# A change to a kernel

A Trainium2 kernel in Tile for eight cores. Each change is traced through the code before it is run; then its result is given, and at the end why.

## The inputs

From the reference program:

~~~python
D_MODEL = 1024
BATCH = 1
SEQ = 1024
DEPTH = 2
GRID_W = 64
CTX_LEN = 256
ROPE_BASE = 10000.0
A_HEADS = 4
A_DQK = D_MODEL // (8 * A_HEADS)
A_DV = 2 * A_DQK
A_WIDTH = A_HEADS * A_DV
A_QK = A_HEADS * 2 * A_DQK
Q_BLOCK = 128
B_HEADS = 4
B_DK = D_MODEL // (4 * B_HEADS)
B_DV = D_MODEL // (4 * B_HEADS)
B_WIDTH = B_HEADS * B_DV
B_QK = B_HEADS * B_DK
RET_CHUNK = 128
RET_LOG_GAMMA = tuple(math.log(1.0 - 2.0 ** (-5 - h)) for h in range(B_HEADS))
C_GROUPS = 4
C_WIDTH = D_MODEL // 4
C_GW = C_WIDTH // C_GROUPS
POOL_WINDOWS = (2, 4, 8, 16)
D_WIDTH = D_MODEL // 4
CONV_K = 31
MIX_WIDTH = A_WIDTH + B_WIDTH + C_WIDTH + D_WIDTH
D_FF = ((8 * D_MODEL + 3 * 256 - 1) // (3 * 256)) * 256
COL_SIZES = (A_QK, A_WIDTH, B_QK, B_WIDTH, A_QK, B_QK, B_WIDTH, B_WIDTH, C_WIDTH, 2 * D_WIDTH)
CTX_COLS = A_QK + A_WIDTH + B_QK + B_WIDTH
IN_COLS = sum(COL_SIZES)
kernel_name = 'hybrid_diffusion_parallel_groups'
_drawn_inputs = setup_float32
def setup_float32(seed: int = 0) -> dict:
    key = jax.random.key(0)
    ks = jax.random.split(key, 28)
    L, D = DEPTH, D_MODEL
    def nrm(k, shape, s):
        return jax.random.normal(k, shape, jnp.float32) * s
    def gain(k, shape):
        return 1.0 + 0.1 * jax.random.normal(k, shape, jnp.float32)
    return {
        'x': nrm(ks[0], (BATCH, SEQ, D), 1.0),
        'c': nrm(ks[1], (BATCH, D), 1.0),
        'ctx': nrm(ks[2], (BATCH, CTX_LEN, D), 1.0),
        'c_ctx': nrm(ks[3], (D,), 1.0),
        'w_ada': nrm(ks[4], (L, D, 6 * D), 0.5 * D ** -0.5),
        'b_ada': nrm(ks[5], (L, 6 * D), 0.02),
        'g_pre_mix': gain(ks[6], (L, D)),
        'g_post_mix': gain(ks[7], (L, D)),
        'g_pre_ffn': gain(ks[8], (L, D)),
        'g_post_ffn': gain(ks[9], (L, D)),
        'w_in': nrm(ks[10], (L, D, IN_COLS), D ** -0.5),
        'w_out': nrm(ks[11], (L, MIX_WIDTH, D), MIX_WIDTH ** -0.5),
        'lam_q1': nrm(ks[12], (L, A_DQK), 0.1),
        'lam_k1': nrm(ks[13], (L, A_DQK), 0.1),
        'lam_q2': nrm(ks[14], (L, A_DQK), 0.1),
        'lam_k2': nrm(ks[15], (L, A_DQK), 0.1),
        'g_subln': gain(ks[16], (L, A_DV)),
        'w_pool': nrm(ks[17], (L, C_GROUPS, C_GW, C_GW), C_GW ** -0.5),
        's_pool': 0.5 + 0.1 * jax.random.normal(ks[18], (L, C_WIDTH), jnp.float32),
        'conv_w': nrm(ks[19], (L, CONV_K, 1, D_WIDTH), CONV_K ** -0.5),
        'conv_b': nrm(ks[20], (L, D_WIDTH), 0.02),
        'conv_ln_g': gain(ks[21], (L, D_WIDTH)),
        'conv_ln_b': nrm(ks[22], (L, D_WIDTH), 0.02),
        'w_conv_out': nrm(ks[23], (L, D_WIDTH, D_WIDTH), D_WIDTH ** -0.5),
        'w_ffn_gate': nrm(ks[24], (L, D, D_FF), D ** -0.5),
        'w_ffn_up': nrm(ks[25], (L, D, D_FF), D ** -0.5),
        'w_ffn_down': nrm(ks[26], (L, D_FF, D), D_FF ** -0.5),
    }
def setup_float32(seed=0):
    import zlib
    import numpy as np
    out = dict(_drawn_inputs(seed))
    spreads = {}
    factors = {'lam_q1': 26.857,
     'lam_k1': 5.361,
     'lam_q2': 8.0,
     'lam_k2': 200.0,
     'conv_b': 8.0,
     'conv_ln_g': 2.724,
     'conv_ln_b': 35.899,
     'g_subln': 3.816,
     's_pool': 3.522}
    for name, (base, spread) in spreads.items():
        noise = np.random.default_rng([zlib.crc32(name.encode()), seed]).standard_normal(out[name].shape)
        drawn = base * np.exp(spread * noise) if base else spread * noise
        out[name] = jnp.asarray(drawn.astype(out[name].dtype))
    for name, factor in factors.items():
        out[name] = (out[name] * factor).astype(out[name].dtype)
    return out
def setup_inputs():
    return {k: jnp.asarray(v).astype(jnp.bfloat16) for k, v in setup_float32(0).items()}
~~~

## The kernel

This version passes the check below. Parts that the changes do not touch are left out, as marked.

~~~python
import math
import numpy as np
import concourse.bass as bass
import concourse.tile as tile
from concourse import mybir
F32 = mybir.dt.float32
BF16 = mybir.dt.bfloat16
ALU = mybir.AluOpType
ACTF = mybir.ActivationFunctionType
AX = mybir.AxisListType
RG = [list(range(8))]
P = 128
KT = 8
# ... lines 14 to 25 left out
def _tables():
# ... lines 27 to 41 left out
    for r in range(8):
# ... lines 43 to 54 left out
        if bwd:
            dt = np.where(m >= cc, np.exp(lg * np.maximum(m - cc, 0)), 0.0)
            dq = np.exp(lg * (128.0 - j))
            we = np.exp(lg * j)
        else:
            dt = np.where(cc >= m, np.exp(lg * np.maximum(cc - m, 0)), 0.0)
            dq = np.exp(lg * (j + 1.0))
            we = np.exp(lg * (127.0 - j))
        f[r, :, F_DT:F_DT + 128] = dt * 0.125 / dq[None]
        f[r, :, F_WE + bwd] = we * 0.125
        f[r, :, F_CD] = math.exp(lg * 128)
# ... lines 66 to 94 left out
def kernel(tc: tile.TileContext, ins: dict, outs: list) -> None:
# ... lines 96 to 107 left out
    with ExitStack() as es:
# ... lines 109 to 111 left out
        wk = es.enter_context(tc.tile_pool(name="wk", bufs=1))
        wp = es.enter_context(tc.tile_pool(name="wp", bufs=8))
        ps = es.enter_context(tc.psum_pool(name="ps", bufs=2))
        def psm(shape, dt=F32):
            return ps.tile(shape, dt, name="m", tag="m", bufs=2)
        def pss(shape, dt=F32):
            return ps.tile(shape, dt, name="s", tag="s", bufs=3)
# ... lines 119 to 153 left out
        for nm_, n in (("g_pre_mix", 8), ("g_post_mix", 8), ("g_pre_ffn", 8), ("g_post_ffn", 8),
                       ("conv_b", 2), ("conv_ln_g", 2), ("conv_ln_b", 2), ("s_pool", 2)):
            VOFF[nm_] = (o, n)
            vlist.append((nm_, o, n))
# ... lines 158 to 184 left out
        def mod_mm(w_ap, n, bo, dst):
            pm = psm([2, 512])
# ... lines 187 to 191 left out
        def small_vecs():
            pv = psm([P, 4, 32], BF16)
            for l in range(2):
                for c_ in range(2):
                    T.transpose(pv[:, 2 * l + c_, 0:31], cw_raw[:, l, 128 * c_:128 * c_ + 128], ident[0:31, 0:31])
            V.tensor_scalar(out=cw[:].rearrange("p l c k -> p (l c) k"), in0=pv[:, :, 0:31], scalar1=0.5, scalar2=None, op0=ALU.mult)
# ... lines 198 to 220 left out
        def load_in(l, j0=0, j1=6, gate=None, split=False):
            res = []
            wi = ins["w_in"][l].rearrange("(k p) c -> p k c", p=P)
            for j in range(j0, j1):
# ... lines 225 to 235 left out
                res.append(ap)
# ... lines 237 to 265 left out
        def load_ada(i, gate=None):
# ... lines 267 to 273 left out
            wa1.append((ap, n, o))
# ... lines 275 to 305 left out
        def mod2_piece(h):
            ap, n, bo = wa1[0]
            if h == 0:
                mbox["pm"] = psm([2, 512])
# ... lines 310 to 328 left out
        def vt_vecs():
            pv = psm([P, 1024], BF16)
            T.transpose(pv[:, 0:16], vrow[:], ident[0:16, 0:16])
            V.tensor_copy(out=vt[:, 0:16], in_=pv[:, 0:16])
        def vt_vecs2():
            pv = psm([P, 1024], BF16)
            T.transpose(pv[:, 0:64], vrow2[:], ident[0:64, 0:64])
            V.tensor_copy(out=vt[:, 16:80], in_=pv[:, 0:64])
# ... lines 337 to 340 left out
        def lam_vecs():
# ... lines 342 to 347 left out
            V.tensor_tensor(out=nlam[:], in0=lsum[:, 1, :], in1=lsum[:, 0, :], op=ALU.subtract)
            for l in range(2):
                li = 0.8 - 0.6 * math.exp(-0.3 * l)
                V.tensor_scalar(out=nlam[:, l:l + 1], in0=nlam[:, l:l + 1], scalar1=-li, scalar2=None, op0=ALU.add)
                V.tensor_scalar(out=gsub[:, l, :], in0=gsr[:, l, :], scalar1=1.0 - li, scalar2=None, op0=ALU.mult)
        hT = per.tile([P, KT, 160], F32, name="hT")
        pxs = [pss([P, 4, P], BF16) for _ in range(2)]
        for k in range(KT):
            T.transpose(pxs[k // 4][:, k % 4, :], x_sb[:, 128 * k:128 * k + 128], ident[:])
        pc_ = psm([P, KT, TC], BF16)
        for k in range(KT):
            T.transpose(pc_[:, k, :], c_sb[:, 128 * k:128 * k + 128], ident[0:TC, 0:TC])
        for half in range(2):
            V.tensor_copy(out=hT[:, 4 * half:4 * half + 4, 0:TL], in_=pxs[half][:])
        S.copy(out=hT[:, :, TL:160], in_=pc_[:])
        diag_pieces[2]()
        mv = per.tile([P, 2, 48, 2], F32, name="mv")
        def mod_T():
            pm = pss([P, 2, 16])
            for v in range(2):
                T.transpose(pm[:, v, :], mall0[:, v, :], identf[0:16, 0:16])
                V.tensor_copy(out=mv[:, 0, 0:16, v], in_=pm[:, v, :])
        amod = per.tile([P, 2, 2, KT, 2], F32, name="amod")
        gmod = per.tile([P, 2, 2, KT, 2], F32, name="gmod")
        def mk_a(l, which):
            cvec = mv[:, l, 8 + 24 * which:16 + 24 * which, :]
            V.tensor_scalar(out=amod[:, l, which], in0=cvec, scalar1=1.0, scalar2=None, op0=ALU.add)
            g_ = vcol(("g_pre_mix", "g_pre_ffn")[which], l, 0, 8).unsqueeze(2).to_broadcast([P, KT, 2])
            V.tensor_tensor(out=amod[:, l, which], in0=amod[:, l, which], in1=g_, op=ALU.mult)
        def mk_g(l, which):
            gv = mv[:, l, 16 + 24 * which:24 + 24 * which, :]
            g_ = vcol(("g_post_mix", "g_post_ffn")[which], l, 0, 8).unsqueeze(2).to_broadcast([P, KT, 2])
            V.tensor_tensor(out=gmod[:, l, which], in0=gv, in1=g_, op=ALU.mult)
        def mv_prep0():
            pm1 = pss([P, 2, 32])
            for v in range(2):
                T.transpose(pm1[:, v, :], mch0[:, v, :], identf[0:32, 0:32])
            V.tensor_copy(out=mv[:, 0, 16:48, :].rearrange("p m v -> p v m"), in_=pm1[:])
            mk_g(0, 0)
            mk_a(0, 1)
            mk_g(0, 1)
        def mv_prep1():
            pm1 = pss([P, 2, 48])
            for v in range(2):
                T.transpose(pm1[:, v, :], mch1[:, v, :], identf[0:48, 0:48])
                pmr = pm1[:, v, :].rearrange("p (r t) -> p r t", t=6)
                V.tensor_copy(out=mv[:, 1, 0:16, v].rearrange("p (r t) -> p r t", t=2), in_=pmr[:, :, 0:2])
                V.tensor_copy(out=mv[:, 1, 16:48, v].rearrange("p (r t) -> p r t", t=4), in_=pmr[:, :, 2:6])
            mk_a(1, 0)
            mk_g(1, 0)
            mk_a(1, 1)
            mk_g(1, 1)
        nhalf = per.tile([P, 16], F32, name="nhalf")
        V.memset(nhalf[:], -0.5)
        rsts = [per.tile([P, 2], F32, name=f"rst{i}") for i in range(2)]
        for t_ in rsts:
            V.memset(t_[:], 1.0)
        rsi = [0]
        def rstd_parts(sq, n, TT, eps, wc, alloc, slow=False, hot=False):
            pr = alloc([P, 512])
            st_ = rsts[rsi[0] % 2]
            rsi[0] += 1
            wt = []
            def warm(n):
                if not hot:
                    return
                if not wt:
                    wt.append(pss([P, 512]))
                for _ in range(n):
                    T.matmul(wt[0][:], ident[:], bt[:, 0:512], start=True, stop=True)
            rr = wk.tile([P, 2], F32, name="rsr", tag="rsr", bufs=2)
            parts = [(0, 0, TL)] + ([(1, TL, TT)] if TT > TL else [])
            def mm(k):
                for c_, a, b in parts:
# ... lines 422 to 436 stand in the diff
        def norm_mod(l, which, TT, sq=None, mid=None, hot=False):
            pre = sq is not None
            if not pre:
                sq = wk.tile([P, KT, 160], BF16, name="sq", tag="sq", bufs=1)
                for k in range(0, KT, 4):
                    S.activation(out=sq[:, k:k + 4, 0:TT], in_=hT[:, k:k + 4, 0:TT], func=ACTF.Square)
            mm, fin = rstd_s(sq, KT, TT, pre, hot)
            for k in range(KT):
                mm(k)
            r_ = fin()
            if mid:
                mid()
            u = wk.tile([P, KT, 160], BF16, name="u", tag="u", bufs=1)
            tmp = wk.tile([P, KT, 160], F32, name="tmpn", tag="tmpn", bufs=1)
            if TT > TL:
                V.tensor_tensor(out=tmp[:, :, TL:TT], in0=hT[:, :, TL:TT], in1=r_[:, TL:TT].unsqueeze(1).to_broadcast([P, KT, TT - TL]), op=ALU.mult)
                for k4 in (0, 4):
                    tc_ = tmp[:, k4:k4 + 4, TL:TT]
                    G.tensor_tensor(out=tc_, in0=tc_, in1=amod[:, l, which, k4:k4 + 4, 1:2].to_broadcast([P, 4, TT - TL]), op=ALU.mult)
                    G.tensor_tensor(out=u[:, k4:k4 + 4, TL:TT], in0=tc_,
                                    in1=mv[:, l, 24 * which + k4:24 * which + k4 + 4, 1:2].to_broadcast([P, 4, TT - TL]), op=ALU.add)
            for k in range(0, KT, 2):
                V.tensor_tensor(out=tmp[:, k:k + 2, 0:TL], in0=hT[:, k:k + 2, 0:TL],
                                in1=r_[:, 0:TL].unsqueeze(1).to_broadcast([P, 2, TL]), op=ALU.mult)
                S.activation(out=u[:, k, 0:TL], in_=tmp[:, k, 0:TL], func=ACTF.Identity,
                             bias=mv[:, l, 24 * which + k, 0:1], scale=amod[:, l, which, k, 0:1])
                V.tensor_scalar(out=u[:, k + 1, 0:TL], in0=tmp[:, k + 1, 0:TL], scalar1=amod[:, l, which, k + 1, 0:1],
                                scalar2=mv[:, l, 24 * which + k + 1, 0:1], op0=ALU.mult, op1=ALU.add)
            return u
        def post_evac(l, which, TT, bk, m0, n, yg, sq, mm):
            S.activation(out=sq[:, m0:m0 + n, 0:TT], in_=bk[:, 0:n, 0:TT], func=ACTF.Square)
            for i in range(n):
                m = m0 + i
                V.tensor_scalar(out=yg[:, m, 0:TL], in0=bk[:, i, 0:TL], scalar1=gmod[:, l, which, m, 0:1], scalar2=None, op0=ALU.mult)
            if TT > TL:
                V.tensor_tensor(out=yg[:, m0:m0 + n, TL:TT], in0=bk[:, 0:n, TL:TT],
                                in1=gmod[:, l, which, m0:m0 + n, 1:2].to_broadcast([P, n, TT - TL]), op=ALU.mult)
        def post_fin(l, TT, yg, fin, want_sq):
            r_ = fin()
            sq2 = wk.tile([P, KT, 160], BF16, name="sq2", tag="sq", bufs=1) if want_sq else None
            for k in range(0, KT, 2):
                V.tensor_tensor(out=yg[:, k:k + 2, 0:TT], in0=yg[:, k:k + 2, 0:TT],
                                in1=r_.unsqueeze(1).to_broadcast([P, 2, TT]), op=ALU.mult)
                E = G if k == 4 else V
                E.tensor_tensor(out=hT[:, k:k + 2, 0:TT], in0=hT[:, k:k + 2, 0:TT], in1=yg[:, k:k + 2, 0:TT], op=ALU.add)
                if want_sq:
                    S.activation(out=sq2[:, k:k + 2, 0:TT], in_=hT[:, k:k + 2, 0:TT], func=ACTF.Square)
            return sq2
        NQA, NQB, NKA, NKB, NVB, NVA = 0, 64, 128, 192, 256, 320
        recv = per.tile([P, 10, 392], BF16, name="recv")
        G.memset(recv[:, :, 384:385], 1.0)
        kATs = [per.tile([P, 1280], BF16, name=f"kATa{c_}") for c_ in range(2)]
        for c_ in range(2):
            V.memset(kATs[c_][:], 1.0)
        hxp = per.tile([P, 512], BF16, name="hxp")
        G.memset(hxp[:], 0.0)
        qpad = per.tile([P, 5, P], BF16, name="qpad")
        G.memset(qpad[:], 0.0)
        ctr = per.tile([P, 2, P], BF16, name="ctr")
        V.tensor_scalar(out=ctr[:, 0, :], in0=ident[:], scalar1=-1.0 / 256, scalar2=None, op0=ALU.add)
        V.memset(ctr[:, 1, :], -1.0 / 256)
        def rope_evac(src, nb, half, co, si, dst, E):
            d = 2 * half
            xb = wk.tile([P, 256], BF16, name="rxb", tag="rxb", bufs=2)
            S.copy(out=xb[:], in_=src)
            x4 = xb[:].rearrange("p (n h f) -> p n h f", h=2, f=half)
            x3 = xb[:].rearrange("p (n d) -> p n d", d=d)
            sb = bt[:, si:si + d].rearrange("p (h f) -> p h f", h=2)
            t1 = wk.tile([P, 256], BF16, name="rt1", tag="rt1", bufs=2)
            t2 = wk.tile([P, 256], BF16, name="rt2", tag="rt2", bufs=2)
            t2v = t2[:].rearrange("p (n h f) -> p n h f", h=2, f=half)
            E.tensor_tensor(out=t1[:].rearrange("p (n d) -> p n d", d=d), in0=x3, in1=bt[:, co:co + d].unsqueeze(1).to_broadcast([P, nb, d]), op=ALU.mult)
            for h in range(2):
# ... lines 510 to 519 left out
        for l in range(2):
            last = l == 1
            nq = TL if last else 160
# ... lines 523 to 546 left out
            p0, p1 = psm([P, 512]), psm([P, 512])
            lat_chunk(0, p0)
            lat_chunk(1, p1)
            pc = ctx_chunks([0, 1] if last else [0, 1, 2], pss)
            p2 = pss([P, 512])
# ... lines 552 to 554 left out
            rope_evac(p1[:, 0:256], 4, 32, B_COSB, B_SINB, sv[:, :, 0, NKB:NKB + 64], G)
            center(p1[:, 256:512], sv[:, :, 0, NVB:NVB + 64], P, "mv4")
# ... lines 557 to 559 left out
            if last:
# ... lines 561 to 581 left out
            p5 = pss([P, 512])
# ... lines 583 to 587 left out
            p4 = psm([P, 512])
            lat_chunk(4, p4)
            th = wk.tile([P, 256], F32, name="th", tag="c")
            S.activation(out=th[:], in_=p5[:, 0:256], func=ACTF.Tanh, scale=0.5)
            V.scalar_tensor_tensor(out=hp[:, 0:256], in0=th[:], scalar=1.0, in1=p4[:, 256:512], op0=ALU.add, op1=ALU.mult)
            S.copy(out=hp[:, 256:512], in_=p4[:, 0:256])
# ... lines 594 to 597 left out
            if not last:
                pc2 = ctx_chunks([4, 5, 3], psm)
# ... lines 600 to 605 left out
            with tc.collective(replica_groups=RG, shared_outs=[edge[:]], sems=1) as cc:
# ... lines 607 to 609 left out
                if not last:
# ... lines 611 to 613 left out
            def gate_chunk(h):
                if h == 0:
                    gb["p"] = psm([P, 512])
# ... lines 617 to 623 left out
            if last:
# ... lines 625 to 634 left out
            if not last:
# ... lines 636 to 638 left out
            if not last:
                c_halo.append(G.tensor_copy(out=hx[32:64], in_=EC[:, bass.ds((pidg + 7) % 8, 1), :].rearrange("p o f -> p (o f)")))
                c_halo.append(G.tensor_copy(out=hx[64:96], in_=EC[:, bass.ds((pidg + 1) % 8, 1), :].rearrange("p o f -> p (o f)")))
# ... lines 642 to 652 left out
            nqb = 4 if last else 5
            qATm = wk.tile([P, 5, P], BF16, name="qATm", tag="qATm", bufs=1)
            pkc = [pss([P, 10, P], BF16) for _ in range(2)]
# ... lines 656 to 661 left out
            pq_ = psm([P, 8, P], BF16)
# ... lines 663 to 673 left out
            def maxblk(b, hf):
                for c_ in (1, 0):
                    sp = pss([P, 1024])
# ... lines 677 to 681 left out
            def maxctx():
                sp = pss([P, 2, 512])
# ... lines 684 to 688 left out
            def qfin(bl):
                pq = pss([P, 8, P], BF16)
# ... lines 691 to 699 left out
            class Attn:
                def __init__(self, blocks):
                    self.bl, self.nb = blocks, len(blocks)
                def start(self):
                    self.po = psm([P, 2, self.nb, 65])
                    zinit(self.po[:].rearrange("p c b e -> p (c b e)"), 130 * self.nb)
                def exp(self, j, ctx=False):
                    b0, nb = (4, 1) if ctx else (self.bl[0], 2)
                    w = 128 * nb
                    pt = wk.tile([P, 2, 2, 256], BF16, name="pT", tag="pT", bufs=5)
                    sp = pss([P, 2, 512])
                    for i in range(2):
                        kb = 2 * j + i
                        for c_ in range(2):
                            T.matmul(sp[:, c_, w * i:w * i + w], kATs[c_][64 * c_:64 * c_ + 64, 128 * kb:128 * kb + 128],
                                     qAT2[64 * c_:64 * c_ + 64, b0:b0 + nb, :].rearrange("p b t -> p (b t)"), start=True, stop=True)
                    S.activation(out=pt[:, :, :, 0:w], in_=sp[:, :, 0:2 * w].rearrange("p c (i t) -> p c i t", i=2), func=ACTF.Exp, scale=SCL)
                    return pt
                def pv(self, j, pt, ctx=False):
                    for i in range(2):
                        kb = 2 * j + i
                        for c_ in range(2):
                            for n_, b in enumerate([2] if ctx else [0, 1]):
                                T.matmul(self.po[:, c_, b, :], pt[:, c_, i, 128 * n_:128 * n_ + 128], recv[:, kb, NVA:NVA + 65],
                                         start=False, stop=(kb == (1 if ctx else 9)), skip_group_check=True)
# ... lines 725 to 742 left out
                def out2(self):
                    nb, t0, ms = self.nb, self.t0, self.ms
                    ab = wk.tile([P, 3, 64], BF16, name="ab", tag="ab", bufs=2)
                    for b in range(nb):
                        V.scalar_tensor_tensor(out=ab[:, b], in0=t0[:, b], scalar=ms[:, b:b + 1], in1=gsub[:, l, :], op0=ALU.mult, op1=ALU.mult)
                    for j in range(2):
                        b0 = 4 * j + self.bl[0]
                        V.tensor_scalar(out=send2[:, b0:b0 + 2, 0:64], in0=ab[:, 0:2], scalar1=ft[:, F_HM + j:F_HM + j + 1], scalar2=None, op0=ALU.mult)
                        if nb == 3:
                            V.tensor_scalar(out=send2c[:, j:j + 1, 0:64], in0=ab[:, 2:3], scalar1=ft[:, F_HM + j:F_HM + j + 1], scalar2=None, op0=ALU.mult)
            ford = list(range(10))
            bord = [1, 0] + list(range(9, 1, -1))
            NB0 = 2 if last else 0
            def ret_tr(dst, col, b0, b1):
                pt = psm([P, 5, P], BF16)
# ... lines 758 to 763 left out
            def ret_pk():
                pk = pss([P, 16, 64])
                for s_ in range(9):
                    T.matmul(pk[0:64, s_, :], kw[:, 0, ford[s_], :], recv[:, ford[s_], NVB:NVB + 64], start=True, stop=False)
                    T.matmul(pk[0:64, s_, :], kw[:, 1, bord[s_], :], recv[:, bord[s_], NVB:NVB + 64], start=False, stop=True)
                pks = wk.tile([64, 9, 64], F32, name="pks", tag="tmpn")
                S.copy(out=st[:, 0, :], in_=pk[0:64, 0, :])
                S.copy(out=pks[:, 1:9], in_=pk[0:64, 1:9, :])
                return pks
            def ret_scan(pks):
                for i in range(1, 9):
                    G.tensor_scalar(out=pks[:, 0, :], in0=st[:, i - 1, :], scalar1=ft[0:64, F_CD:F_CD + 1], scalar2=None, op0=ALU.mult)
                    G.tensor_tensor(out=st[:, i, :], in0=pks[:, 0, :], in1=pks[:, i, :], op=ALU.add)
            def ret_stm():
                S.activation(out=stm[:, 0, 0:9], in_=st[:, 0:9], func=ACTF.Copy, scale=ft[0:64, F_HM:F_HM + 1])
                G.tensor_scalar(out=stm[:, 1, 0:9], in0=st[:, 0:9], scalar1=ft[0:64, F_HM + 1:F_HM + 2], scalar2=None, op0=ALU.mult)
            def ret_sc(g0, n):
                sp = pss([P, 8, P])
                for i in range(n):
                    T.matmul(sp[:, i, :], kBT[:, g0 + i, :], qBT[:, g0 + i, :], start=True, stop=True)
                V.tensor_tensor(out=scd[:, g0:g0 + n, :], in0=sp[:, 0:n, :], in1=ft[:, F_DT:F_DT + P].unsqueeze(1).to_broadcast([P, n, P]), op=ALU.mult)
            def ret_out():
                nb = 10 - NB0
                yr = pss([P, 16, 64])
                yf = yr[:].rearrange("p a b -> p (a b)")
                zinit(yf[:, 64 * NB0:512], 512 - 64 * NB0)
                zinit(yf[:, 512:640], 128)
                for b in range(NB0, 10):
                    T.matmul(yr[:, b, :], scd[:, b, :], recv[:, b, NVB:NVB + 64], start=False, stop=False, skip_group_check=True)
                for b in range(NB0, 10):
                    ops = [(j, od.index(b) - 1) for j, od in enumerate((ford, bord)) if od.index(b) > 0]
                    for n_, (j, s_) in enumerate(ops):
                        T.matmul(yr[:, b, :], qBT[:, b, :], stm[:, j, s_, :], start=False, stop=(n_ == len(ops) - 1), skip_group_check=True)
                ysq = wk.tile([P, 10, 64], BF16, name="ysq", tag="qATm", bufs=1)
                yms = wk.tile([P, 10], F32, name="yms", tag="yms", bufs=1)
                S.activation(out=ysq[:, NB0:10], in_=yr[:, NB0:10, :], func=ACTF.Square)
                return yr, yms, ysq
            def ret_ms(yms, ysq):
                nb = 10 - NB0
                V.tensor_reduce(out=yms[:, NB0:10], in_=ysq[:, NB0:10], axis=AX.X, op=ALU.add)
                V.tensor_scalar(out=yms[:, NB0:10], in0=yms[:, NB0:10], scalar1=4.0 / 64, scalar2=ft[:, F_EPS:F_EPS + 1], op0=ALU.mult, op1=ALU.add)
                G.tensor_tensor(out=yms[:, NB0:10], in0=yms[:, NB0:10], in1=nhalf[:, 0:nb], op=ALU.pow)
            def ret_out2(yr, yms):
                V.tensor_tensor(out=send2[:, :, 64:128], in0=yr[:, 2:10, :], in1=yms[:, 2:10].unsqueeze(2).to_broadcast([P, 8, 64]), op=ALU.mult)
                if not last:
                    V.tensor_tensor(out=send2c[:, :, 64:128], in0=yr[:, 0:2, :], in1=yms[:, 0:2].unsqueeze(2).to_broadcast([P, 2, 64]), op=ALU.mult)
            yT = wk.tile([P, KT, 160], BF16, name="yT", tag="yT", bufs=1)
            win = wk.tile([P, 2, 256], BF16, name="win", tag="win", bufs=1)
            cbb = wk.tile([P, 2, 160], BF16, name="cbb", tag="cbb", bufs=1)
            xc = wk.tile([P, 2, 160], F32, name="xc", tag="xc", bufs=1)
            sqc = wk.tile([P, 2, 160], BF16, name="sqc", tag="sqc", bufs=1)
            xa = wk.tile([P, 2, 160], F32, name="xa", tag="xa", bufs=1)
            thv = wk.tile([P, 2, 160], F32, name="thv", tag="thv", bufs=1)
            sc = wk.tile([P, 2, 160], BF16, name="sc", tag="scc", bufs=1)
            dT = wk.tile([P, 2, 160], BF16, name="dT", tag="dT", bufs=1)
            box = {}
            def c_win():
                pw = psm([P, 2, 256])
                for c_ in range(2):
                    cs_ = slice(128 * c_, 128 * c_ + 128)
                    T.matmul(pw[:, c_, 16:144], hp[:, cs_], ident[:], start=True, stop=True)
                    T.matmul(pw[:, c_, 0:16], hx[:, cs_], bt[:, B_SEL:B_SEL + 16], start=True, stop=True)
                    T.matmul(pw[:, c_, 144:256], hx[:, cs_], bt[:, B_SEL + 16:B_SEL + 128], start=True, stop=True)
                S.copy(out=win[:], in_=pw[:])
            def c_diag(c_, j0, j1, ctx):
                if c_ == 0 and j0 == 0 and not ctx:
                    box["pcv"] = psm([P, 2, 160])
                pcv = box["pcv"]
                for j in range(j0, j1):
                    if ctx:
                        T.matmul(pcv[:, c_, TL:160], diag[c_][:, j, :],
                                 win[:, c_, 160:256].rearrange("p (b s) -> p b s", b=2)[:, :, 1 + j:17 + j],
                                 start=(j == 0), stop=(j == 30))
                    else:
                        T.matmul(pcv[:, c_, 0:TL], diag[c_][:, j, :], win[:, c_, 1 + j:1 + j + TL], start=(j == 0), stop=(j == 30))
            def c_bias():
                for c_ in range(2):
                    S.activation(out=cbb[:, c_, 0:nq], in_=box["pcv"][:, c_, 0:nq], func=ACTF.Identity, bias=vcol("conv_b", l, c_))
            def c_center():
                pm = psm([P, 2, 160])
                for e in range(2):
                    for c_ in range(2):
                        T.matmul(pm[:, e, 0:nq], ctr[:, 0 if e == c_ else 1, :], cbb[:, c_, 0:nq], start=(c_ == 0), stop=(c_ == 1))
                S.activation(out=sqc[:, :, 0:nq], in_=pm[:, :, 0:nq], func=ACTF.Square)
                S.copy(out=xc[:, :, 0:nq], in_=pm[:, :, 0:nq])
            def c_rstd():
# ... lines 850 to 856 stand in the diff
                for c_ in range(2):
                    S.activation(out=thv[:, c_, 0:nq], in_=xc[:, c_, 0:nq], func=ACTF.Tanh, scale=hlb[:, l, c_:c_ + 1], bias=hlb[:, l, 2 + c_:3 + c_])
                    G.tensor_scalar(out=xa[:, c_, 0:nq], in0=xc[:, c_, 0:nq], scalar1=vcol("conv_ln_g", l, c_), scalar2=vcol("conv_ln_b", l, c_), op0=ALU.mult, op1=ALU.add)
            def c_silu():
                V.scalar_tensor_tensor(out=sc[:, :, 0:nq], in0=thv[:, :, 0:nq], scalar=1.0, in1=xa[:, :, 0:nq], op0=ALU.add, op1=ALU.mult)
            def c_pw2():
                pd = pss([P, 2, 160])
                for e in range(2):
                    for c_ in range(2):
                        T.matmul(pd[:, e, 0:nq], wco[:, l, c_, 128 * e:128 * e + 128], sc[:, c_, 0:nq], start=(c_ == 0), stop=(c_ == 1))
                S.mul(out=yT[:, 6:8, 0:nq], in_=pd[:, :, 0:nq], mul=0.5)
            def p_band():
                pp = psm([P, 2, 160])
                for g in range(4):
                    gs = slice(256 + 64 * g, 320 + 64 * g)
                    o_ = pp[64 * (g % 2):64 * (g % 2) + 64, g // 2, :]
                    b0 = 128 * g
                    T.matmul(o_[:, 0:TL], hp[:, gs], bt[:, B_BC + b0:B_BC + b0 + 128], start=True, stop=False)
                    T.matmul(o_[:, 0:TL], hx[:, gs], bt[:, B_BH + b0:B_BH + b0 + 128], start=False, stop=True)
                    if not last:
                        T.matmul(o_[:, TL:160], hx[:, gs], bt[:, B_BX + 32 * g:B_BX + 32 * g + 32], start=True, stop=True)
                S.copy(out=dT[:, :, 0:nq], in_=pp[:, :, 0:nq])
            def p_mix():
                py = psm([P, 2, 160])
                for t_ in range(2):
                    T.matmul(py[:, t_, 0:nq], wpl[:, l, t_, :], dT[:, t_, 0:nq], start=True, stop=True)
                    S.activation(out=yT[:, 4 + t_, 0:nq], in_=py[:, t_, 0:nq], func=ACTF.Copy, scale=vcol("s_pool", l, t_))
            fill = []
            for c_ in range(2):
                for j0 in range(0, 31, 8):
                    fill.append(lambda c_=c_, j0=j0: c_diag(c_, j0, min(31, j0 + 8), False))
                if not last:
                    fill.append(lambda c_=c_: c_diag(c_, 0, 31, True))
            fill.reverse()
            def fl(n=1):
                for _ in range(n):
                    if fill:
                        fill.pop()()
            A0, A1 = Attn([0, 1] if last else [0, 1, 4]), Attn([2, 3])
            groups = [(2, 8)] if last else [(0, 5), (5, 5)]
            e = 1 if last else 2
            if last:
                maxblk(0, 0)
                ret_tr(kBT, NKB, 0, 5)
                c_win()
                maxblk(0, 1)
                ret_tr(kBT, NKB, 5, 10)
                fl(1)
                maxblk(1, 0)
# ... lines 906 to 911 stand in the diff
                gate_chunk(0)
                maxblk(0, 1)
                gate_chunk(1)
                ret_tr(kBT, NKB, 0, 5)
                maxblk(1, 0)
                gate_fin()
                ret_tr(kBT, NKB, 5, 10)
                c_win()
                maxblk(1, 1)
# ... lines 921 to 989 stand in the diff
                recv2c = per.tile([TC, 8, P], BF16, name="recv2c")
                ro.append(recv2c[:])
            with tc.collective(replica_groups=RG, shared_outs=ro, sems=1) as cc:
                (rs,) = cc.sems
                tot = cc.remote_dma_broadcast_einops(recv2[:], send2[:], remote_sem=rs, rearrange="R p S f -> S p R f")
                if not last:
# ... lines 996 to 1011 stand in the diff
                rr = rv.rearrange("p (h c) f -> p h c f", c=2)
                sl = slice(0, np_)
                V.tensor_tensor(out=yab[sl, 0:256].rearrange("p (h f) -> p h f", f=64), in0=rr[:, :, 0, 0:64], in1=rr[:, :, 1, 0:64], op=ALU.add)
                for c_ in range(2):
                    V.tensor_tensor(out=t1[sl, c_], in0=rr[:, :, c_, 64:128], in1=hf64(gt[:, 256 * c_:256 * c_ + 256]), op=ALU.mult)
# ... lines 1017 to 1028 stand in the diff
            half_proj(2)
            if not last:
                pt = combine(TC, recv2c[:], gatec[:], "yabc")
                S.copy(out=yT[:, 0:4, TL:160], in_=pt[:, :, 0:TC])
            def proj_post(which, kts, lhs, rhs, bks, want_sq, firsts, hot):
                yg = wk.tile([P, KT, 160], F32, name="yg", tag="tmpn", bufs=1)
                sq = wk.tile([P, KT, 160], BF16, name="sq", tag="sq", bufs=1)
                for bk, (m0, n) in zip(bks, mgroups):
                    for i in range(n):
                        for kk_, k in enumerate(kts):
                            T.matmul(bk[:, i, 0:nq], lhs[k][:, 128 * (m0 + i):128 * (m0 + i) + 128], rhs[:, k, 0:nq],
                                     start=(firsts and kk_ == 0), stop=(kk_ == len(kts) - 1), skip_group_check=not firsts)
                    post_evac(l, which, nq, bk, m0, n, yg, sq, None)
                mm, fin = rstd_s(sq, KT, nq, hot=hot)
                for k in range(KT):
                    mm(k)
                return post_fin(l, nq, yg, fin, want_sq)
            sq2 = proj_post(0, (0, 1, 2, 3), w_out, yT, bks, True, False, last)
            if l == 0:
                mod2_piece(0)
                mod2_piece(1)
                mod2_piece(0)
            u2 = norm_mod(l, 1, nq, sq2, hot=last)
            if l == 0:
                mod2_piece(1)
            if l == 0:
                diag, diag_pieces = build_diag(1)
                for f_ in diag_pieces:
                    f_()
            act = wk.tile([P, FT, 160], BF16, name="act", tag="A", bufs=1)
            for f0 in range(0, FT, 3):
                n = min(3, FT - f0)
                pg = pss([P, 2, 512])
                if f0 == 0:
                    for gi in range(2):
                        zinit(pg[:, gi, 0:480], 480)
                    for k in range(KT):
                        for gi, key in enumerate(("g", "u")):
                            for i in range(n):
                                T.matmul(pg[:, gi, 160 * i:160 * i + nq], w_gu[key][i][:, k, :], u2[:, k, 0:nq], start=False, stop=(k == KT - 1), skip_group_check=True)
                else:
                    for gi, key in enumerate(("g", "u")):
                        for i in range(n):
                            for k in range(KT):
                                T.matmul(pg[:, gi, 160 * i:160 * i + nq], w_gu[key][f0 + i][:, k, :], u2[:, k, 0:nq], start=(k == 0), stop=(k == KT - 1))
                sg = wk.tile([P, 3, 160], BF16, name="sg", tag="sg", bufs=2)
                pg4 = pg[:, :, 0:480].rearrange("p a (i t) -> p a i t", i=3)
                S.activation(out=sg[:, 0:n, 0:nq], in_=pg4[:, 0, 0:n, 0:nq], func=ACTF.Silu)
                V.tensor_tensor(out=act[:, f0:f0 + n, 0:nq], in0=sg[:, 0:n, 0:nq], in1=pg4[:, 1, 0:n, 0:nq], op=ALU.mult)
            if l == 0:
                mv_prep1()
            bks = [psm([P, 3, 160]), psm([P, 3, 160]), pss([P, 3, 160])]
            exp_set()
            sq2 = proj_post(1, tuple(range(FT)), w_dn, act, bks, not last, True, not last)
            if not last:
                u = norm_mod(1, 0, 160, sq2, hot=True)
        startup.__exit__(None, None, None)
        hb = wk.tile([P, KT, P], BF16, name="hb", tag="x")
        ot = wk.tile([P, 1024], BF16, name="ot", tag="c")
        oalls = [wk.tile([P, 8, 512], BF16, name="oall", tag="diag", bufs=2) for _ in range(2)]
        for hf in range(2):
            V.tensor_copy(out=hb[:, 4 * hf:4 * hf + 4], in_=hT[:, 4 * hf:4 * hf + 4, 0:TL])
            po = psm([P, 512], BF16)
            for k in range(4):
                T.transpose(po[:, 128 * k:128 * k + 128], hb[:, 4 * hf + k, :], ident[:])
            V.tensor_copy(out=ot[:, 512 * hf:512 * hf + 512], in_=po[:])
        with tc.collective(replica_groups=RG, shared_outs=[oalls[0][:], oalls[1][:]], sems=2) as cc:
            incs = [cc.remote_dma_broadcast_einops(oalls[hf][:], ot[:, 512 * hf:512 * hf + 512], remote_sem=cc.sems[hf], repeat="R p f -> S p R f") for hf in range(2)]
            for hf in range(2):
                cc.wait_inc(cc.sems[hf], incs[hf], acquire=[oalls[hf][:]])
        for hf in range(2):
            nc.sync.dma_start(out=out[0].rearrange("(r p) f -> p r f", p=P)[:, :, 512 * hf:512 * hf + 512], in_=oalls[hf][:])
~~~

## The check

Each version is built for the chip and then run in the instruction-level simulator with its race detector on. The run must end, and the outputs must be finite and agree with the reference within bounds. A version can fail by a data race, a semaphore race, a deadlock, NaN or inf, wrong values, a read of memory that it has not written, or a refusal by the build. The simulator fills memory that was never written with NaN and refuses most reads of bytes that still belong to an earlier tile. Tile gives a tile its slot at its first write; tiles of one tag take their slots in the order in which the code first writes them, while other ready work may be reordered; a deadlock over slots is found when the kernel is built. The race detector takes semaphore waits and drains, with what follows from them, as order. Queue order serves between TensorE's matmuls and transposes, except in the row-tile case below; on another engine it does not order a compute instruction's write after an earlier compute instruction's read, whatever the distance. It also counts as data races, when nothing orders them, two engines on one PSUM bank and 32-partition quadrant, reads included; two matmuls from different row tiles of one tiling mode into one bank and quadrant; and two Pool instructions in which different Q7 cores both read or both write the same 16 partitions, the cores being counted from each operand's start partition. A wait on an engine's compute instruction covers its earlier compute instructions. Most reads of SBUF or PSUM bytes last written under another tensor's name are refused, padding included.

## Change 1, to the kernel above

~~~diff
--- before.py
+++ after.py
@@ -422,15 +422,20 @@
                     T.matmul(pr[0:b - a, c_:c_ + 1], sq[:, k, a:b], wc, start=(k == 0 and c_ == 0), stop=(k == n - 1), skip_group_check=True)
                 if k % 2 == 1 and k < n - 1 and slow:
                     warm(1)
-            def fin():
+            def fin_a():
                 for c_, a, b in parts:
                     V.tensor_scalar(out=st_[0:b - a, c_:c_ + 1], in0=pr[0:b - a, c_:c_ + 1], scalar1=eps, scalar2=None, op0=ALU.add)
                 G.tensor_tensor(out=rr[:, 0:len(parts)], in0=st_[:, 0:len(parts)], in1=nhalf[:, 0:len(parts)], op=ALU.pow)
+            def fin_b():
                 warm(2)
                 for c_, a, b in parts:
                     T.matmul(pr[:, 128 + a:128 + b], rr[0:b - a, c_:c_ + 1].to_broadcast([b - a, P]), identf[0:b - a, 0:b - a], start=True, stop=True)
                 warm(2)
                 return pr[:, 128:128 + TT]
+            def fin():
+                fin_a()
+                return fin_b()
+            fin.a, fin.b = fin_a, fin_b
             return mm, fin
         def rstd_s(sq, n, TT, slow=False, hot=False):
             return rstd_parts(sq, n, TT, 1e-6, ones[:, 0:1], pss, slow, hot)
@@ -850,7 +855,8 @@
                 mm, fin = rstd_parts(sqc, 2, nq, 1e-5, ones4[:, 0:1], psm)
                 mm(0)
                 mm(1)
-                box["fin"] = fin
+                fin.a()
+                box["fin"] = fin.b
             def c_mul():
                 r_ = box["fin"]()
                 V.tensor_tensor(out=xc[:, :, 0:nq], in0=xc[:, :, 0:nq], in1=r_.unsqueeze(1).to_broadcast([P, 2, nq]), op=ALU.mult)
@@ -906,6 +912,7 @@
                 ret_tr(qBT, NQB, 2, 6)
                 fl(1)
                 maxblk(1, 1)
+                ret_scan(ret_pk())
                 fl(2)
             else:
                 maxblk(0, 0)
@@ -921,69 +928,67 @@
                 ret_tr(qBT, NQB, 0, 5)
                 fl(1)
                 maxctx()
+                ret_scan(ret_pk())
                 fl(1)
             qneg(0, 2)
             maxblk(2, 0)
             qfin([0, 1] if last else [0, 1, 4])
             ret_tr(qBT, NQB, 6 if last else 5, 10)
-            fl(e)
+            fl(1)
             maxblk(2, 1)
             pts = [A0.exp(0)]
-            ret_scan(ret_pk())
+            fl(e)
             maxblk(3, 0)
             A0.start()
+            pts.append(A0.exp(1))
             fl(e)
-            pts.append(A0.exp(1))
             A0.pv(0, pts[0])
             maxblk(3, 1)
-            fl(1)
             pts.append(A0.exp(2))
+            fl(e)
+            ret_stm()
             A0.pv(1, pts[1])
-            if l == 0:
-                mv_prep0()
             qneg(2, 2)
             pts.append(A0.exp(3))
+            ret_sc(*groups[0])
             qfin([2, 3])
             pts.append(A0.exp(4))
-            fl(e)
-            ret_stm()
             A0.pv(2, pts[2])
-            ret_sc(*groups[0])
             p0 = A1.exp(0)
+            for g_ in groups[1:]:
+                ret_sc(*g_)
             A0.pv(3, pts[3])
+            p1 = A1.exp(1)
+            A0.pv(4, pts[4])
             if not last:
                 pC = A0.exp(0, True)
-            for g_ in groups[1:]:
-                ret_sc(*g_)
-            p1 = A1.exp(1)
-            fl(99)
-            A0.pv(4, pts[4])
-            if not last:
                 A0.pv(0, pC, True)
             A0.out1()
             p2 = A1.exp(2)
-            c_bias()
-            yr, yms, ysq = ret_out()
+            fl(99)
             A0.out1b()
+            p3_ = A1.exp(3)
             A1.start()
             A1.pv(0, p0)
-            p3_ = A1.exp(3)
-            c_center()
+            p4 = A1.exp(4)
+            yr, yms, ysq = ret_out()
+            c_bias()
+            A1.pv(1, p1)
             ret_ms(yms, ysq)
             A0.out2()
-            A1.pv(1, p1)
-            p4 = A1.exp(4)
-            p_band()
             A1.pv(2, p2)
-            c_rstd()
+            c_center()
             A1.pv(3, p3_)
-            ret_out2(yr, yms)
             A1.pv(4, p4)
             A1.out1()
+            c_rstd()
             A1.out1b()
+            ret_out2(yr, yms)
+            A1.out2()
             c_mul()
-            A1.out2()
-            p_mix()
+            p_band()
+            if l == 0:
+                mv_prep0()
             recv2 = wk.tile([P, 8, P], BF16, name="recv2", tag="recv2")
             ro = [recv2[:]]
             if not last:
@@ -996,16 +1001,16 @@
                     tot += cc.remote_dma_broadcast_einops(recv2c[:], send2c[:], remote_sem=rs, rearrange="R (S p) b f -> S (b p) R f", sizes={"p": 16})
                 cc.wait_inc(rs, tot, acquire=ro)
             mgroups = [(0, 3), (3, 3), (6, 2)]
-            bks = [psm([P, 3, 160]), psm([P, 3, 160]), pss([P, 3, 160])]
+            bks = []
             def half_proj(g, ks=(4, 5, 6, 7)):
+                if ks[0] == 4:
+                    bks.append((pss if g == 2 else psm)([P, 3, 160]))
                 bk, (m0, n) = bks[g], mgroups[g]
                 if ks[0] == 4:
                     zinit(bk[:, 0:n, :].rearrange("p a b -> p (a b)"), 160 * n)
                 for k in ks:
                     for i in range(n):
                         T.matmul(bk[:, i, 0:nq], w_out[k][:, 128 * (m0 + i):128 * (m0 + i) + 128], yT[:, k, 0:nq], start=False, stop=False, skip_group_check=True)
-            half_proj(0, (4, 5))
-            half_proj(1, (4, 5))
             def combine(np_, rv, gt, tg):
                 yab = wk.tile([P, 512], BF16, name=tg, tag=tg, bufs=1)
                 t1 = wk.tile([P, 2, 4, 64], BF16, name="ct", tag="ct", bufs=1)
@@ -1017,12 +1022,15 @@
                 V.tensor_tensor(out=yab[sl, 256:512].rearrange("p (h f) -> p h f", f=64), in0=t1[sl, 0], in1=t1[sl, 1], op=ALU.add)
                 if np_ == P:
                     c_silu()
+                    p_mix()
                 pt = pss([P, 4, P], BF16)
                 for k in range(4):
                     T.transpose(pt[:, k, 0:np_], yab[sl, 128 * k:128 * k + 128], ident[sl, 0:np_])
                 return pt
             pt = combine(P, recv2[:], gate[:], "yab")
             V.tensor_copy(out=yT[:, 0:4, 0:TL], in_=pt[:, :, 0:TL])
+            half_proj(0, (4, 5))
+            half_proj(1, (4, 5))
             c_pw2()
             half_proj(0, (6, 7))
             half_proj(1, (6, 7))
~~~

### Trace

1. Hunks in order.
 - `fin` splits into `fin_a` (V add into `st_`, G `pow` into `rr`) and `fin_b` (broadcast matmuls into `pr`); attributes `fin.a`, `fin.b`.
 - `c_rstd` calls `fin.a()` and boxes `fin.b`; `pr` has tag "m".
 - `ret_scan(ret_pk())` moves up in both branches (tag "s" `pk`, tag "tmpn" `pks`, `st`).
 - The attention/conv/retention body is reordered: "m" tiles pcv, A0.po, A1.po, `pm`, `pr`, `pp`; "s" tiles; "pT" with 5 slots; `mv_prep0` moves to the end.
 - `bks` starts empty and is appended in `half_proj`; the two (4, 5) calls move later.
 - `p_mix` moves into `combine`, after `c_silu`.

2. The split. `fin` still calls `fin_a()` then returns `fin_b()`, so `rstd_s` callers get the same instructions. `fin.a` and `fin.b` are set before `return mm, fin`. In `c_rstd`, mm(0) and mm(1) precede `fin.a()`, so the stop matmul is traced before the V read of `pr[0:b - a, c_:c_ + 1]`. Could another call take `st_` or `rr` between `fin.a` and `fin.b`? `rsts` alternate, and from `c_rstd` to `c_mul` the printed calls are `A1.out1b`, `ret_out2`, `A1.out2`; the printed bodies among them make no `rstd_parts`. `rr` has two slots. Closed by `def c_mul(): r_ = box["fin"]()`, which gets `pr[:, 128:128 + TT]`. V, G and then the matmul on `rr` are true data dependences that Tile orders with semaphores. G touches only SBUF here, both operands from partition 0.

3. `ret_pk` earlier. It reads `kw` and `recv[..., NVB:NVB + 64]`. Who writes `kw` lies in left-out lines. The calls it now passes are fl, `qneg`, `maxblk(2, *)`, `qfin`, `ret_tr(qBT, ...)` and `A0.exp(0)`. The names and the printed bodies of these concern q, the maxima and the conv; the bodies of `qneg`, `qfin` and `ret_tr` are left out in part. Nothing printed makes one of them a producer of `kw`. In bank terms each pair is start=True then start=False on one 64-column group and is complete before the next start, so the bit clearing over the bank spoils no open sum. Then `st[:, 0]` and `pks[:, 1:9]` are copied; for i = 1, `pks[:, 0]` = `st[:, 0]`·CD and `st[:, 1]` follows; i = 8 ends with `st[:, 8]`. `ret_stm` comes after that. `pks` takes "tmpn", whose next printed writer is `yg` in `proj_post`, far later.

4. "m", two slots, l = 0. The first fl creates pcv (slot a). `ret_tr(qBT, NQB, 5, 10)` uses slot b and frees it. `A0.start()` takes b. Next first write: `A1.start()`. The question is whether it can hang, since pcv is now held until `c_bias`, which follows it. A1.po must therefore get b, so A0.po's last reader must precede it. `A0.out1()` and `A0.out1b()` are left out in part, but `out2` reads only `t0`, `ms` and `gsub`, and both out1 calls stand before `A1.start()`; `self.po` has no printed reader after that. So b frees with no dependence on A1.

5. Onward: `c_bias` needs all ten fills (2·(4+1)); `fl(99)` drains them before. Slot a frees. `c_center` takes a, and it is free after the `sqc` and `xc` reads. `c_rstd`'s `pr` takes a while A1.po may still own b. `c_mul` reads the last of `pr`; its V and later S work waits on nothing behind. `p_band` then has two free slots. `p_mix`'s `py` is next, freed by its S evacuation; then bks[0] and bks[1] take both. Between them and `proj_post`, `c_pw2` and `combine` use pss, so no "m" request waits on a held bank. `mod2_piece`'s psm comes after `post_evac`. No cycle.

6. Accumulation in pcv: latent groups of `c_` = 0 finish at j = 30 before the ctx start=True, and `c_` = 1 starts after both. Other matmuls interleaved now write other banks, since two live tiles never share one. Layer 1 has eight fills with the same sequence.

7. "s", three slots of two banks. `sp`, `pk` and `ret_sc`'s tile are each consumed straight after. `yr` is the long one: `ret_out` to `ret_out2`. Traced between are `c_bias`, `A1.pv`, `ret_ms`, `A0.out2`, `c_center`, `out1`, `c_rstd`, `out1b`; none of the printed ones asks pss, as `c_rstd` passes psm and not hot. `mv_prep0` asks after `ret_out2`. In the tail, `pt`, `pd`, then bks[2], then the ctx `pt`: at most three, and the early ones have ready readers.

8. "pT", five slots, l = 0. Order: t0..t4, p0, p1, pC, p2, p3_, p4. p0 needs t0 (`pv(0)`, earlier); p1 needs t1; pC needs t2, freed by `A0.pv(2, ...)`; p2 needs t3; p3_ needs t4, freed by `A0.pv(4, ...)`; p4 needs pC or p0, both used earlier. Each release is traced before its claimant. In layer 1 there is no pC, and p0 to p4 fit. `qfin([2, 3])` precedes `A1.exp(0)`, `qfin([0, 1, 4])` precedes `A0.exp(0)`, and ctx block 4 is covered.

9. Retention inputs: both `ret_sc` groups and `ret_stm` precede `ret_out`, so every `scd` and `stm` read has a writer. `ysq` shares "qATm" with `qATm`, whose uses by q preparation come before the last qfin as far as printed. `send2` gets columns 0:64 from both out2 calls and 64:128 from `ret_out2` before the broadcast; `send2c` gets 0:64 from `A0.out2()` and 64:128 from `ret_out2`.

10. `bks`. g = 0 then g = 1 with (4, 5) append psm tiles; (6, 7) skips the append and the zinit; `half_proj(2)` appends pss at index 2 with its default ks. Index and length agree with `mgroups`, and `proj_post` gets three. A list rebuilt each layer keeps no old tile. In zero-filled form start=False is fine, as `zinit` stays before the first matmul.

11. `p_mix` in `combine`: only np_ == P runs it, once. It reads `dT` from `p_band` and writes `yT[:, 4:6, 0:nq]` before `half_proj(0, (4, 5))`. `c_pw2` writes 6:8 before (6, 7). For l = 0 the ctx columns of 0:4 arrive before `proj_post`.

12. `mv_prep0` later: its `gmod[:, 0]` and `amod[:, 0, 1]` are first read in `proj_post` and `norm_mod(0, 1)`, both after. Its transposes read `mch0`, whose writer is unseen but was already needed earlier in trace order.

13. Collisions: PSUM readers and writers of one tile are linked by Tile, and the bank is serialized for two engines, which covers the V read of `pr` beside the later matmul into `pr`. The A0/A1 row tiles at partitions 0 and 64 write separate banks, `sp[:, 0]` and `sp[:, 1]`. Pool operands in the moved blocks start at partition 0, so the cores agree.

14. Weighing: no fault was found. The riskiest point is `A1.start()` while pcv still holds an "m" slot; `A0.out1()` standing ahead of it closes that. The remaining doubt is hidden lines, chiefly the `kw` writer and the out1 bodies. The forecast is a pass.

Verdict before the run: it passes the check (chance of passing: 88 in 100).

### Result

The version passed the check.

## Why change 1 passed

A near version read memory that it had not written, or went out of bounds:

~~~text
concourse.bass_interp.WorkerFailure: Worker process crashed during simulation: 2 (exit code 1), 3 (exit code 1), 4 (exit code 1), 5 (exit code 1), 6 (exit code 1), 7 (exit code 1), 8 (exit code 1)
Worker 2 raised RuntimeError: Attempt to read data for sbuf tensor gmod_261 (id: 54) accessed memory that's uninitialized
(The other workers' errors are in this exception's `raised`, and on stderr.)
~~~

From that version to this one:

~~~diff
--- before.py
+++ after.py
@@ -988,4 +988,6 @@
             c_mul()
             p_band()
+            if l == 0:
+                mv_prep0()
             recv2 = wk.tile([P, 8, P], BF16, name="recv2", tag="recv2")
             ro = [recv2[:]]
~~~

One place where it could break was the moved call `mv_prep0()`. The fourth hunk deletes the call that stood after `A0.pv(1, pts[1])` and writes it again after `p_band()`, still under `if l == 0:`.

That function is the only printed caller of `mk_g(0, 0)`, `mk_a(0, 1)` and `mk_g(0, 1)`, which fill layer 0's `gmod` and the second half of its `amod`. It also copies into `mv[:, 0, 16:48, :]`.

The first printed reader is `post_evac`, called from `proj_post(0, ...)`, which takes `gmod[:, l, which, m, 0:1]` as a scalar operand. That call comes later in the same layer, so the new place still writes before the read, and Tile orders the pair.

The near version differs only by lacking these two lines. Its run stopped with `gmod_261` "accessed memory that's uninitialized", which fits a missing `mk_g` for layer 0. The message names the tensor but not the reading instruction; `post_evac` in `proj_post(0, ...)` is the likely one.

The deciding rule, that a version can fail by a read of memory that it has not written, comes from the check and its message. On a chip the near version was not run.

The trace in hindsight. Step 12 decided it: it puts the first reads of `gmod[:, 0]` and `amod[:, 0, 1]` in `proj_post` and `norm_mod(0, 1)`, after the moved call. Step 14 names the "m" slots as the riskiest point, though the near run points at `mv_prep0`. One detail in step 4 is wrong: `out2` also reads `ab` and `ft`, not only `t0`, `ms` and `gsub`; it still does not read `self.po`, so the conclusion stands. Steps 3, 4, 9 and 12 lean on left-out lines: the `kw` writer, the out1 bodies, the uses of `qATm` and the writer of `mch0`. The pass settles these for the simulator's run and the build's slot check.

To carry over. When a call that fills parameter tiles is removed from one place in a reordering, find where the diff writes it again and check that this stands before the first reader of every part of a tile that it fills.
